# A change to a kernel

A Trainium2 kernel in raw Bass. Each change is traced through the code before it is run; then its result is given, and at the end why.

## The inputs

From the reference program:

~~~python
D_MODEL = 1024
BATCH = 1
SEQ = 512
DEPTH = 1
CHUNK = 64
CONV_DIM = D_MODEL // 2
CONV_WIDTH = 31
N_HEADS = 8
HEAD_DIM = 64
ATT_DIM = N_HEADS * HEAD_DIM
QBLOCK = 128
D_FF = ((8 * D_MODEL + 3 * 256 - 1) // (3 * 256)) * 256
EPS = 1e-6
IN_COLS = 2 * CONV_DIM + 3 * ATT_DIM + 2 * D_MODEL
MOBA_HEADS = D_MODEL // 128
MOBA_WIDTH = MOBA_HEADS * HEAD_DIM
DIFF_HEADS = D_MODEL // 256
DIFF_QK_WIDTH = DIFF_HEADS * 2 * HEAD_DIM
DIFF_VDIM = 2 * HEAD_DIM
DIFF_WIDTH = DIFF_HEADS * DIFF_VDIM
MIX_WIDTH = MOBA_WIDTH + DIFF_WIDTH
IN_WIDTH = 4 * MOBA_WIDTH + 2 * DIFF_QK_WIDTH + 2 * DIFF_WIDTH
MOBA_BLOCK = 256
MOBA_TOPK = 3
MOBA_QCHUNK = 32
DIFF_QBLOCK = 128
NORM_EPS = 1e-6
NEG_INF = -1e30
_drawn_inputs = setup_inputs
def setup_inputs(seed=0):
    out = dict(first_inputs(seed))
    for name, value in second_inputs(seed + 1).items():
        if name != "x":
            out[name + "_2"] = value
    return out
def setup_inputs(seed=0):
    import zlib
    import numpy as np
    out = dict(_drawn_inputs(seed))
    spreads = {}
    factors = {'conv_ln_b': 4.366,
     'b_conv_branch': 2.746,
     'norm_g_2': 7.524,
     'moba_q_norm_2': 8.0,
     'moba_k_norm_2': 8.0,
     'diff_q_norm_2': 8.0,
     'diff_k_norm_2': 8.0,
     'lambda_q1_2': 8.0,
     'lambda_k1_2': 6.279,
     'lambda_q2_2': 5.84,
     'lambda_k2_2': 8.0,
     'diff_subln_2': 8.0}
    for name, (base, spread) in spreads.items():
        noise = np.random.default_rng([zlib.crc32(name.encode()), seed]).standard_normal(out[name].shape)
        drawn = base * np.exp(spread * noise) if base else spread * noise
        out[name] = __import__('jax').numpy.asarray(drawn.astype(out[name].dtype))
    for name, factor in factors.items():
        out[name] = (out[name] * factor).astype(out[name].dtype)
    return out
~~~

## The kernel

This version passes the check below. Parts that the changes do not touch are left out, as marked.

~~~python
from contextlib import ExitStack
import numpy as np
import concourse.bass as bass
from concourse import mybir
F32 = mybir.dt.float32
F32R = mybir.dt.float32r
BF16 = mybir.dt.bfloat16
ALU = mybir.AluOpType
ACT = mybir.ActivationFunctionType
AX = mybir.AxisListType
P = 128
T = 512
D = 1024
KC = D // P
TB = T // P
CONV = 512
CC = CONV // P
# ... lines 18 to 21 left out
EPS = 1.0e-6
# ... lines 23 to 31 left out
VEC = {}
# ... lines 33 to 39 left out
class Steps:
    def __init__(self, eng, sem):
        self.eng, self.sem, self.base, self.k, self.i, self.per = eng, sem, 0, 0, None, 0
    def do(self, instruction):
        instruction.then_inc(self.sem, 1)
        self.k += 1
        return instruction
    def wait(self, back=0):
        n = self.base + self.k - back
        self.eng.wait_ge(self.sem, n if self.i is None else self.i * self.per + n)
# ... lines 50 to 53 left out
    def leave(self, rounds):
        assert self.k == self.per, f"{self.sem}: {self.k} steps in a round, not {self.per}"
        self.base += self.per * (self.first + rounds)
        self.i, self.k = None, 0
def two_layer_block(nc, xT, vecs, wstream, outT):
    with ExitStack() as ctx:
        at = {}
        top = [-(-nc.sbuf_base // 128) * 128]
        def place(name, shape, dt, offset=None):
            size = int(np.prod(shape[1:])) * (2 if dt == BF16 else 4)
            if offset is None:
                offset = top[0]
                top[0] += -(-size // 128) * 128
            at[name] = offset
            return nc.alloc_sbuf_tensor_at(name, shape, dt, offset=offset)
        def sem(name):
            return ctx.enter_context(nc.semaphore(name))
        ones = place("ones", [P, P], F32)
        ident = place("ident", [P, P], F32)
        head_sel = place("head_sel", [P, 62], F32)
# ... lines 74 to 82 stand in the diff
        b_hi = place("b_hi", [P, KC, T], F32R)
        b_lo = place("b_lo", [P, KC, T], F32R)
        w_raw = place("w_raw", [P, 4, UNIT], F32)
        w_hi = place("w_hi", [P, 2, UNIT], F32R)
        w_lo = place("w_lo", [P, 2, UNIT], F32R)
        vec = place("vec", [P, NVEC], F32)
        ident_bf = place("ident_bf", [P, P], BF16)
        mask_bf = place("mask_bf", [P, P], BF16)
        tri = place("tri", [P, P], F32R)
        neg_ones = place("neg_ones", [P, P], F32R)
        scale_row = place("scale_row", [P, T], F32)
        lam_prod = place("lam_prod", [P, 2, 64], F32, at["vec"] + 4 * VEC["conv_w"])
        arena = top[0]
        limit = nc.sbuf_usable_end
        def arena_map(start=arena):
            pos = [start]
            def put(name, shape, dt):
                size = int(np.prod(shape[1:])) * (2 if dt == BF16 else 4)
                t = place(name, shape, dt, pos[0])
# ... lines 102 to 151 left out
        put = arena_map(at["a_hi"])
# ... lines 153 to 156 left out
        r_exp3 = put("r_exp3", [P, TB, P], F32)
        put = arena_map()
        y_qk = put("y_qk", [P, 16, T], F32)
        v2_tok = put("v2_tok", [P, TB, 2 * CONV], F32)
        dist = put("dist", [P, T], F32)
        second = arena_map(at["dist"] + 4 * T)
        bias_h = place("bias_h", [P, T], F32, at["vec"] + 4 * VEC["lambdas"])
        assert at["bias_h"] + 4 * T <= at["scale_row"]
        att2 = second("att2", [P, 2, T], F32)
# ... lines 166 to 168 left out
        k2_lo = second("k2_lo", [P, T], F32R)
        v2_hi = second("v2_hi", [P, TB, P + 64], F32R)
        v2_lo = second("v2_lo", [P, TB, P + 64], F32R)
        s2 = second("s2", [P, 2, 1280], F32)
# ... lines 173 to 180 stand in the diff
        sel_t = place("sel_t", [P, 16, P], F32R, at["b_lo"] + 4 * 16 * P)
        put = arena_map(at["att2"])
        sq_q = put("sq_q", [P, 16, T], F32)
        put = arena_map(at["pt_hi"])
# ... lines 185 to 188 left out
        out_sb = place("out_sb", [P, KC, T], F32, at["y_qk"])
        ps = ctx.enter_context(nc.psum_tensor("ps", [P, 8, 512], F32))
        psf = ps[:, :, :].rearrange("p b n -> p (b n)")
        gain_loaded, vec_loaded, x_again = sem("gain_loaded"), sem("vec_loaded"), sem("x_again")
        x_loaded = [sem(f"x_loaded{n}") for n in range(KC)]
        half_loaded, half_hi, half_lo = sem("half_loaded"), sem("half_hi"), sem("half_lo")
        raw_loaded = [sem(f"raw_loaded{n}") for n in range(4)]
        hi_ready, lo_ready, units_done = sem("hi_ready"), sem("lo_ready"), sem("units_done")
        consts = sem("consts")
        tile_drained, conv_tiles, m1_ready, att_tiles = sem("tile_drained"), sem("conv_tiles"), sem("m1_ready"), sem("att_tiles")
        split_hi, split_lo = sem("split_hi"), sem("split_lo")
        sq_ready, acc_ready, stat_ready, var_ready, std_ready = (
            sem("sq_ready"), sem("acc_ready"), sem("stat_ready"), sem("var_ready"), sem("std_ready"))
        rexp_ready, row_ready, row_copied = sem("rexp_ready"), sem("row_ready"), sem("row_copied")
        sig_ready = sem("sig_ready")
        vec_step, act_step, pool_step = sem("vec_step"), sem("act_step"), sem("pool_step")
        stage_hi, stage_lo, vstage_hi, vstage_lo = sem("stage_hi"), sem("stage_lo"), sem("vstage_hi"), sem("vstage_lo")
        z_ready, ln_ready, sp_ready = sem("z_ready"), sem("ln_ready"), sem("sp_ready")
        sph_ready, spl_ready, r_ready = sem("sph_ready"), sem("spl_ready"), sem("r_ready")
        pah_ready, pal_ready, lo_clamped = sem("pah_ready"), sem("pal_ready"), sem("lo_clamped")
        av_ready, att_hi_done, att_drained = sem("av_ready"), sem("att_hi_done"), sem("att_drained")
        taps_done, mean_ready, conv_y, ln_var, ln_root = (
            sem("taps_done"), sem("mean_ready"), sem("conv_y"), sem("ln_var"), sem("ln_root"))
        conv_clamped, conv_sig, conv_act = sem("conv_clamped"), sem("conv_sig"), sem("conv_act")
        x_new, sel_ready, dist_ready = sem("x_new"), sem("sel_ready"), sem("dist_ready")
        ssq_ready, rows_var, rows_std, rows_ready = sem("ssq_ready"), sem("rows_var"), sem("rows_std"), sem("rows_ready")
# ... lines 215 to 222 stand in the diff
        out_read, raw_copied, dsq_ready, dss_ready, dvar_ready, drs_ready, d_final, att2_final, mixed_ready = (
            sem("out_read"), sem("raw_copied"), sem("dsq_ready"), sem("dss_ready"), sem("dvar_ready"),
            sem("drs_ready"), sem("d_final"), sem("att2_final"), sem("mixed_ready"))
        pool_held, gap_zeroed = sem("pool_held"), sem("gap_zeroed")
        stored = sem("stored")
        block = ctx.enter_context(nc.Block())
        def col(name, j=0, n=1):
            if isinstance(j, int):
                return vec[:, VEC[name] + j:VEC[name] + j + n]
            return vec[:, bass.ds(j + VEC[name], n)]
        def chunk(buf, j):
            if isinstance(j, int):
                return buf[:, j, :]
            return buf[:, bass.ds(j, 1), :].rearrange("p a n -> p (a n)")
        HEADS = 8
        Z_COL = (0, 512, 1024, 896)
# ... lines 239 to 247 left out
        LN_SQ = (q_raw[:, 0, :], k_raw[:, 0, :], q_raw[:, 1, :], k_raw[:, 1, :])
        ln_v, ln_t, ln_y = q_raw[:, 0, :], q_raw[:, 1, :], k_raw[:, 0, :]
        CONV_E = (q_raw[:, 0, :], q_raw[:, 1, :], k_raw[:, 1, :], k_raw[:, 0, :])
        S_COL = (896, 1024, 512, 0)
        P_COL = (0, 512, 1024, 896)
        CONSTS = 14
        OUT_BANK, PT_BANK, S_BANK, GATE_BANK = 0, 1, 4, 7
        W2_BANKS = (7, 5, 0, 1, 2, 3, 4, 6)
        def is_diff(c):
            return c % 2 == 0
        def chunk_of(c):
            return (4 if is_diff(c) else 0) + c // 2
        def tq_of(c, head=0):
# ... lines 261 to 271 stand in the diff
            def load_x(c):
                sp_eng.dma_start(resid[:, c, :], xT[:, c, :]).then_inc(x_loaded[c], 16)
            sp_eng.dma_start(vec[:, 0:KC], vecs[:, 0:KC]).then_inc(gain_loaded, 16)
            load_x(0)
# ... lines 276 to 301 left out
        def _(pe):
            def products(out, s_hi, s_lo, m_hi, m_lo, first=False, last=False):
                pe.matmul(out, s_hi, m_hi, start=first, stop=False, skip_group_check=True)
                pe.matmul(out, s_hi, m_lo, start=False, stop=False, skip_group_check=True)
                return pe.matmul(out, s_lo, m_hi, start=False, stop=last, skip_group_check=True)
            def unit_tile(n, slot, bank, m_hi, m_lo, chunks=KC, at_chunk=0, first=True, last=True, fresh=None, late=None, middle=None):
                pe.wait_ge(lo_ready, n + 1)
                for c in range(chunks):
# ... lines 310 to 316 left out
                    mm = products(ps[:, bank, :], w_hi[:, slot, w], w_lo[:, slot, w],
# ... lines 318 to 325 left out
            def total(acc, n):
                pe.wait_ge(acc_ready, n)
                for b in range(TB):
                    mm = pe.matmul(ps[:, 6, b:b + 1], acc[:, 0, b * P:(b + 1) * P], ones[:, 0:1],
# ... lines 330 to 334 left out
            def first_four(u0, t0, m_hi, m_lo, x_hi, x_lo, fresh):
# ... lines 336 to 338 left out
                def piece(k, c):
                    mm = products(ps[:, FIRST_BANKS[k], :], *weights(k, c), m_hi[:, c, :], m_lo[:, c, :],
# ... lines 341 to 353 left out
            def spread(r_exp, q):
                pe.wait_ge(rexp_ready, q + 1)
                for b in range(TB):
                    mm = pe.matmul(ps[:, 7, b * P:(b + 1) * P], r_exp[:, b, :], ident[:, :], start=True, stop=True)
                mm.then_inc(row_ready, 1)
            def token_tiles(u0):
                for u in range(4):
                    pe.wait_ge(lo_ready, u0 + u + 1)
                    for kk in range(2):
                        c = 2 * u + kk
                        for b in range(TB):
                            tok = slice(b * P, (b + 1) * P)
                            w = slice(kk * 512, (kk + 1) * 512)
                            mm = products(ps[:, b, :], a_hi[:, c, tok], a_lo[:, c, tok],
# ... lines 368 to 370 left out
            for c in range(KC):
# ... lines 372 to 375 left out
                mm = products(ps[:, 0, :], w_hi[:, 0, w], w_lo[:, 0, w], a_hi[:, c, :], a_lo[:, c, :],
# ... lines 377 to 386 left out
            def scores(h):
                c, rows = h // 2, slice(64 * (h % 2), 64 * (h % 2) + 64)
# ... lines 389 to 395 left out
                for o in Z_COL:
                    mm = pe.matmul(z[:, o:o + P], ident_bf[:, :], mask_bf[:, :], start=False, stop=False, skip_group_check=True)
                mm.then_inc(z_ready, 1)
            def suffix_sums(h):
# ... lines 400 to 405 left out
                for j in range(TB):
                    for j2 in range(j + 1, TB):
                        o = Z_COL[j] + (j2 - j) * P
                        width = (TB - j2) * P
                        for parts in (sp_hi, sp_lo):
                            mm = pe.matmul(z[:, o:o + width], neg_ones[:, :], parts[:, Z_COL[j2]:Z_COL[j2] + width],
                                           start=False, stop=False, skip_group_check=True)
                mm.then_inc(r_ready, 1)
            def weighted_values(h):
# ... lines 415 to 424 left out
                for j in range(TB):
                    w = slice(Z_COL[j], Z_COL[j] + (TB - j) * P)
                    mm = products(ps[:, 7, j * P:T], v_hi[:, j, :], v_lo[:, j, :], pa_hi[:, w], pa_lo[:, w], first=j == 0)
# ... lines 428 to 437 left out
            def half_tile(n, side, bank, m_hi, m_lo, at_chunk, chunks=range(CC)):
                for c in chunks:
                    w = slice((side * CC + c) * P, (side * CC + c + 1) * P)
                    mm = products(ps[:, bank, :], w_hi[:, n % 2, w], w_lo[:, n % 2, w], m_hi[:, at_chunk + c, :], m_lo[:, at_chunk + c, :],
# ... lines 442 to 451 left out
            def conv_mean():
                pe.wait_ge(taps_done, 1)
                pe.wait_ge(tile_drained, CREDIT + T_G + 6)
                for c in range(CC):
                    mm = pe.matmul(ps[:, 0, :], ones[:, :], conv_acc[:, c, :], start=c == 0, stop=c == CC - 1)
                mm.then_inc(mean_ready, 1)
            def conv_square_sum():
                pe.wait_ge(att_drained, 1)
                for c in range(CC):
                    pe.wait_ge(sq_ready, KC + c + 1)
                    mm = pe.matmul(ps[:, 7, :], ones[:, :], LN_SQ[c], start=c == 0, stop=c == CC - 1)
# ... lines 463 to 547 left out
            for j in range(16):
                pe.wait_ge(sq_ready, 5 * KC + CC + j + 1)
                mm = pe.matmul(ps[0:32, 4, :], head_sel[:, 30 - 2 * j:62 - 2 * j], sq_q[:, j, :],
                               start=j == 0, stop=j == 15)
            mm.then_inc(ssq_ready, 1)
            def value_piece(u0, n, rows=False):
# ... lines 554 to 556 left out
                w = slice(kk * 512, (kk + 1) * 512)
                for b in range(TB):
                    tok = slice(b * P, (b + 1) * P)
                    mm = products(ps[:, b, :], a_hi[:, n, tok], a_lo[:, n, tok], w_hi[:, u % 2, w], w_lo[:, u % 2, w],
                                  first=n == 0, last=n == KC - 1)
                    if kk and b == TB - 1:
                        mm.then_inc(units_done, 1)
                    if rows:
                        norm_row(4 * n + b)
            def norm_row(n):
                if n >= 2:
                    pe.wait_ge(nb_used, n - 1)
                j, bank = NORM_ORDER[n], 6 + n % 2
# ... lines 570 to 576 stand in the diff
                if hd:
                    pe.wait_ge(s2_biased, 4 * hd)
                for b in (3, 2, 0, 1):
                    o = S_BANK * 512 + S_COL[b]
                    width = (b + 1) * P
                    tok = slice(b * P, (b + 1) * P)
                    mm = products(psf[:, o:o + width], q2_hi[rows, tok], q2_lo[rows, tok],
                                  k2_hi[rows, 0:width], k2_lo[rows, 0:width], first=b != 0)
# ... lines 585 to 591 stand in the diff
                    for b in range(j, TB):
                        src = S_COL[b] + j * P
                        o = PT_BANK * 512 + P_COL[j] + (b - j) * P
                        mm = pe.transpose(psf[:, o:o + P], s2[:, head, src:src + P], ident[:, :])
# ... lines 596 to 615 stand in the diff
                    pe.wait_ge(lo_ready, U_G2 + c + 1)
                for k in range(4 * half, 4 * half + 4):
                    w = slice(k * P, (k + 1) * P)
                    mm = products(ps[:, GATE_BANK, :], w_hi[:, c % 2, w], w_lo[:, c % 2, w], a_hi[:, k, :], a_lo[:, k, :],
                                  first=k == 0)
                if half:
# ... lines 622 to 628 stand in the diff
                    j = W2_ORDER[n]
                    w = slice(j * P, (j + 1) * P)
                    mm = products(ps[:, W2_BANKS[t], :], w_hi[:, t % 2, w], w_lo[:, t % 2, w], b_hi[:, j, :], b_lo[:, j, :],
                                  first=n == 0, last=n == KC - 1)
                if last == KC:
                    mm.then_inc(units_done, 1)
# ... lines 635 to 641 left out
            for n in range(KC):
                value_piece(U_V2 + 4, n, rows=n < 4)
# ... lines 644 to 651 left out
            for c in range(0, KC, 2):
                more = c + 2 < KC
# ... lines 654 to 657 left out
                if more:
# ... lines 659 to 661 left out
                if more:
# ... lines 663 to 665 left out
                if not more:
# ... lines 667 to 670 left out
                if more:
                    gate_half(c + 2, 0)
                    scores2(c + 3, 0)
                else:
# ... lines 675 to 686 stand in the diff
        @block.scalar
        def _(act):
            A = Steps(act, act_step)
            def split_weights(n4, k, width=UNIT):
# ... lines 691 to 693 left out
                act.activation(w_hi[:, k % 2, 0:width], w_raw[:, k, 0:width], ACT.Copy).then_inc(hi_ready, 1)
            def ahead(n4, k, width=UNIT):
                split_weights(n4 if k < 2 else n4 + 1, (k + 2) % 4, width)
            def std(q):
                act.wait_ge(var_ready, q + 1)
                act.activation(ncol[:, 0, :], ps[:, 6, TB:2 * TB], ACT.Sqrt).then_inc(std_ready, 1)
            def split_first(u, k, hi):
                act.wait_ge(raw_loaded[k], (u // 4 + 1) * 16)
                act.activation(hi, w_raw[:, k, :], ACT.Copy).then_inc(hi_ready, 1)
            def split_next(u, k):
                act.wait_ge(raw_loaded[k], (u // 4 + 2) * 16)
                act.wait_ge(units_done, u + k + 1)
                act.activation(w_hi[:, k, :], w_raw[:, k, :], ACT.Copy).then_inc(hi_ready, 1)
            def row(q, dst):
                act.wait_ge(row_ready, q + 1)
                act.activation(dst[:, :], ps[:, 7, :], ACT.Copy).then_inc(row_copied, 1)
# ... lines 710 to 774 left out
            def head_out(h):
                rows = slice(64 * (h % 2), 64 * (h % 2) + 64)
# ... lines 777 to 931 left out
            def square_q(j, k):
                act.wait_ge(tile_drained, j + (CREDIT + T_Q2 + 1))
                act.activation(chunk(sq_q, j), chunk(y_qk, j), ACT.Square).then_inc(sq_ready, 1)
# ... lines 935 to 948 left out
            def stage_qk2(c):
                act.wait_ge(nb_used, 2 * c + 2)
                if c:
                    act.wait_ge(s2_ready, 2 * c)
                j = chunk_of(c)
                act.activation(q2_hi[:, :], y_qk[:, j, :], ACT.Copy).then_inc(qk2_hi, 1)
# ... lines 955 to 971 stand in the diff
                act.wait_ge(pt_ready, tq + 1)
                if tq:
                    act.wait_ge(av2_ready, tq)
                act.activation(pt_hi[:, :], psf[:, PT_BANK * 512:PT_BANK * 512 + 1280], ACT.Copy).then_inc(pth_ready, 1)
            def gate_sigmoid(c):
                e = gate_e[:, chunk_of(c), :]
                act.wait_ge(gate_clamped, c + 1)
                A.do(act.activation(e, e, ACT.Exp, scale=-1.0))
                A.wait()
                A.do(act.activation(e, e, ACT.Ln, bias=1.0))
                A.wait()
                act.activation(e, e, ACT.Exp, scale=-1.0).then_inc(gate_sig, 1)
            def square_out(c):
                act.wait_ge(raw_copied, c // 2 + 1)
# ... lines 986 to 999 stand in the diff
            split_unit(U_V2 + 2)
            act.wait_ge(rows_ready, 1)
            act.wait_ge(rows_zeroed, 2)
            act.activation(rows_hi[0:32, :], ps[0:32, 5, :], ACT.Copy).then_inc(rows_hi_ready, 1)
# ... lines 1004 to 1013 stand in the diff
            stage_qk2(1)
            for c in range(0, KC, 2):
                more = c + 2 < KC
# ... lines 1017 to 1019 left out
                if c:
                    exponentials(c, 1)
                    gate_sigmoid(c - 1)
                    stage_v2(c)
# ... lines 1024 to 1026 left out
                if more:
# ... lines 1028 to 1030 left out
                stage_v2(c + 1)
# ... lines 1032 to 1035 left out
                if more:
# ... lines 1037 to 1048 left out
        def _(dve):
            V = Steps(dve, vec_step)
            def ts(out, in0, s1, op0, s2_=None, op1=None):
                if op1 is None:
                    return dve.tensor_scalar(out, in0, s1, None, op0)
                return dve.tensor_scalar(out, in0, s1, s2_, op0, op1)
            def tt(out, in0, in1, op):
                return dve.tensor_tensor(out, in0, in1, op)
# ... lines 1057 to 1089 left out
            def add_square(sq, n_sq, c):
                dve.wait_ge(sq_ready, n_sq + c + 1)
                V.wait()
                add = V.do if c < KC - 1 else (lambda x: x.then_inc(acc_ready, 1))
# ... lines 1094 to 1112 left out
            def some_taps(first, last):
                for n in range(first, last):
                    c, k = n // TAPS, n % TAPS
                    src, w = u_pad[:, c, k:k + T], col("conv_w", n)
# ... lines 1117 to 1130 left out
            def glu_drain(n):
                dst = glu_b if n % 2 else glu_a
# ... lines 1133 to 1136 left out
            def qk_drain(n):
                dst = k_raw if n % 2 else q_raw
                drain(dst[:, n // 2, :], None, U_QK + n, QK_BANKS[n % 2])
            def gate_drain(g):
                dst = g_lo8[:, g, :] if g < KC else g_hi8[:, g - KC, :]
# ... lines 1142 to 1159 left out
            def head_low(h):
                rows = slice(64 * (h % 2), 64 * (h % 2) + 64)
# ... lines 1162 to 1296 left out
            def new_residual(q, src, sq, n_sq, gain_post, gain_next, dst_hi, dst_lo, n_hi, r_exp):
# ... lines 1298 to 1303 left out
                for c in range(KC):
                    V.do(tt(src[:, c, :], src[:, c, :], ps[:, 7, :], ALU.mult))
                    V.wait()
                    dve.scalar_tensor_tensor(out=resid[:, c, :], in0=src[:, c, :], scalar=col(gain_post, c),
                                             in1=resid[:, c, :], op0=ALU.mult, op1=ALU.add).then_inc(x_new, 1)
# ... lines 1309 to 1318 left out
            def up_pairs(i, banks):
                for kk in range(2):
# ... lines 1321 to 1324 left out
                    dve.wait_ge(tile_drained, i * 4 + (CREDIT + T_UP + 2 * kk + 2))
                    tt(up_h[:, kk, :], up_u[:, kk, :], up_s[:, kk, :], ALU.mult).then_inc(x_new, 1)
                    dve.wait_ge(split_hi, i * 2 + (3 * KC + CC + kk + 1))
                    low(chunk(h_lo, j), up_h[:, kk, :], chunk(h_hi, j)).then_inc(split_lo, 1)
# ... lines 1329 to 1336 stand in the diff
            V.wait()
            V.do(ts(small[:, 4:5], small[:, 4:5], -LAMBDA_INIT, ALU.add))
            copy_tiles(ffo, sq_f, 3 * KC + CC)
            new_residual(3, ffo, sq_f2, 4 * KC + CC, "g_ffn_post", "g_2", a_hi, a_lo, 3 * KC + CC + FC, r_exp3)
            for k in range(4):
                drain(y_qk[:, k, :], None, U_Q2 + k, FIRST_BANKS[k])
            with dve.Fori(1, 4) as i:
                for k in range(4):
                    drain(chunk(y_qk, i * 4 + k), None, i * 4 + (U_Q2 + k), k)
            dve.wait_ge(ssq_ready, 1)
            rows_v, rows_u = ps[0:32, 5, :], ps[0:32, 4, :]
            ts(rows_v, rows_u, 1.0 / 64, ALU.mult, EPS, ALU.add).then_inc(rows_var, 1)
            dve.wait_ge(rows_std, 1)
            V.do(dve.reciprocal(rows_y[:, :], rows_t[:, :]))
            V.wait()
            V.do(tt(rows_u, rows_v, rows_y[:, :], ALU.mult))
            V.wait()
            V.do(dve.scalar_tensor_tensor(out=rows_u, in0=rows_u, scalar=-0.5, in1=rows_y[:, :], op0=ALU.mult, op1=ALU.mult))
            V.wait()
            dve.scalar_tensor_tensor(out=rows_v, in0=rows_u, scalar=1.5, in1=rows_y[:, :], op0=ALU.add, op1=ALU.mult
# ... lines 1357 to 1359 left out
            def drain_values(u0, at_col):
                dve.wait_ge(units_done, u0 + 4)
                for n in range(TB):
                    ts(v2_tok[:, n, at_col:at_col + CONV], ps[:, n, :], ncol[:, 2, n:n + 1], ALU.mult).then_inc(tile_drained, 1)
            drain_values(U_V2, CONV)
            gains = [small[:, 5:6]] * 4 + [small[:, 6:7]] * 4 + [col("moba_k")] * 4 + [col("diff_k")] * 4
            for n, j in enumerate(NORM_ORDER):
                dve.wait_ge(nb_ready, n + 1)
# ... lines 1368 to 1374 stand in the diff
            def biased(c, head):
                hd = 2 * c + head
                V.wait()
                dve.wait_ge(s2_ready, hd + 1)
                if c:
                    dve.wait_ge(pt_ready, tq_of(c - 1, head) + 1)
                V.do(dve.memset(small[:, 24:25], 0.0))
# ... lines 1382 to 1411 stand in the diff
            def gate2_drain(c):
# ... lines 1413 to 1486 stand in the diff
                tt(out_sb[:, t, :], ps[:, W2_BANKS[t], :], resid[:, t, :], ALU.add).then_inc(tile_drained, 1)
        @block.gpsimd
        def _(pool):
            def low_weights(n4, k, width=UNIT):
# ... lines 1491 to 1495 left out
            pool.memset(ones[:, :], 1.0).then_inc(consts, 1)
            pool.memset(ident[:, :], 0.0).then_inc(consts, 1)
# ... lines 1498 to 1503 left out
            for m in (ident, ident_bf):
                pool.affine_select(out=m[:, :], in_=m[:, :], compare_op=ALU.not_equal, fill=1.0, base=0,
                                   pattern=[[-1, P]], channel_multiplier=1).then_inc(consts, 1)
            pool.affine_select(out=mask_bf[:, :], in_=mask_bf[:, :], compare_op=ALU.is_gt, fill=NEG, base=0,
                               pattern=[[1, P]], channel_multiplier=-1).then_inc(consts, 1)
            pool.affine_select(out=tri_f[:, :], in_=tri_f[:, :], compare_op=ALU.is_ge, fill=0.0, base=0,
# ... lines 1510 to 1518 stand in the diff
            pool.memset(head_sel[0:64, 30:31], 1.0).then_inc(consts, 1)
            pool.wait_ge(consts, 13)
            pool.memset(head_sel[64:P, 31:32], 1.0).then_inc(consts, 1)
            pool.wait_ge(consts, 14)
# ... lines 1523 to 1538 left out
            def conv_clamp(c):
                pool.wait_ge(conv_y, CC + c + 1)
                pool.tensor_scalar(CONV_E[c], conv_acc[:, c, :], col("ln_b", c), -80.0, ALU.add, ALU.max).then_inc(conv_clamped, 1)
# ... lines 1542 to 1611 left out
            def hold():
                held.wait()
                held.do(pool.tensor_tensor(small[:, 28:29], small[:, 26:27], small[:, 27:28], ALU.add))
            def low_of(out, in0, high):
                return pool.tensor_tensor(out, in0, high.bitcast(F32), ALU.subtract)
            def stage_qk(c):
                j = chunk_of(c)
                for n, (dst, src, hi) in enumerate(((q2_lo, j, q2_hi), (k2_lo, KC + j, k2_hi))):
                    pool.wait_ge(qk2_hi, 2 * c + n + 1)
                    hold()
                    low_of(dst[:, :], y_qk[:, src, :], hi[:, :]).then_inc(qk2_lo, 1)
            def stage_v(c):
# ... lines 1624 to 1633 stand in the diff
                pool.tensor_scalar(gate_e[:, j, :], gate_g[:, j, :], -80.0, None, ALU.max).then_inc(gate_clamped, 1)
            def gate_silu(c):
                j = chunk_of(c)
                pool.wait_ge(gate_sig, c + 1)
                pool.tensor_tensor(gate_e[:, j, :], gate_g[:, j, :], gate_e[:, j, :], ALU.mult).then_inc(gate_act, 1)
            def gated_out(c):
                pool.wait_ge(gate_act, c + 1)
                pool.wait_ge(d_final, c // 2 + 1)
                pool.tensor_tensor(att2[:, 0, :], att2[:, 0, :], gate_e[:, chunk_of(c), :], ALU.mult).then_inc(att2_final, 1)
            def mixed_low(c):
                j = chunk_of(c)
                pool.wait_ge(split_hi, 4 * KC + CC + FC + c + 1)
# ... lines 1646 to 1651 stand in the diff
            stage_v(0)
            low_unit(U_V2 + 6)
            low_unit(U_V2 + 7)
# ... lines 1655 to 1658 left out
            for c in range(2, KC, 2):
                more = c + 2 < KC
# ... lines 1661 to 1673 left out
                if more:
# ... lines 1675 to 1720 left out
def kernel(**inputs):
# ... lines 1722 to 1724 left out
    def rows(x):
# ... lines 1726 to 1728 left out
    both = [np.concatenate([a[n][0], a[n][0]])[:, None] for n in ("moba_q_norm_2", "moba_k_norm_2", "diff_q_norm_2", "diff_k_norm_2")]
# ... lines 1730 to 1746 left out
~~~

## The check

Each version is built for the chip and then run in the instruction-level simulator with its race detector on. The run must end, and the outputs must be finite and agree with the reference within bounds. A version can fail by a data race, a semaphore race, a deadlock, NaN or inf, wrong values, a read of memory that it has not written, or a refusal by the build. The simulator fills memory that was never written with NaN and refuses most reads of bytes that still belong to an earlier tile.

## Change 1, to the kernel above

~~~diff
--- before.py
+++ after.py
@@ -74,9 +74,9 @@
         ncol = place("ncol", [P, 4, 4], F32)
         small = place("small", [P, 32], F32)
         smax = place("smax", [P, 2, 4], F32)
-        neg_max = place("neg_max", [P, 2, 4], F32)
-        den = place("den", [P, 2, 4], F32)
-        rden = place("rden", [P, 2, 4], F32)
+        fac = place("fac", [P, 4], F32)
+        den = place("den", [P, 2, 2, 4], F32)
+        rden = place("rden", [P, 4], F32)
         resid = place("resid", [P, KC, T], F32)
         a_hi = place("a_hi", [P, KC, T], F32R)
         a_lo = place("a_lo", [P, KC, T], F32R)
@@ -173,8 +173,11 @@
         pt_hi = second("pt_hi", [P, 1280], F32R)
         pt_lo = second("pt_lo", [P, 1280], F32R)
         d_sq = place("d_sq", [P, T], F32, at["y_qk"] + 4 * T * 4)
-        d_v = place("d_v", [P, T], F32, at["y_qk"] + 4 * T * 12)
         d_y = place("d_y", [P, T], F32, at["y_qk"])
+        vd_hi = place("vd_hi", [P, TB, P], F32R, at["y_qk"] + 4 * T * 12)
+        vd_lo = place("vd_lo", [P, TB, 2 * CONV], F32R, at["v2_tok"])
+        rx_d = place("rx_d", [P, TB, P], F32, at["y_qk"] + 4 * T * 8)
+        rx_m = place("rx_m", [P, TB, P], F32, at["y_qk"] + 4 * T * 5)
         gate_g = place("gate_g", [P, KC, T], F32, at["b_lo"])
         gate_e = place("gate_e", [P, KC, T], F32, at["b_hi"])
         sel_f = place("sel_f", [P, 16, P], F32, at["b_lo"])
@@ -215,8 +218,9 @@
         rows_zeroed, rows_hi_ready, rows_split = sem("rows_zeroed"), sem("rows_hi_ready"), sem("rows_split")
         nb_ready, nb_used = sem("nb_ready"), sem("nb_used")
         lam_sum, lam_exp = sem("lam_sum"), sem("lam_exp")
-        s2_ready, s2_biased, max_ready, p2_exp, p2_norm = (
-            sem("s2_ready"), sem("s2_biased"), sem("max_ready"), sem("p2_exp"), sem("p2_norm"))
+        s2_ready, s2_biased, p2_exp, p2_joined = (
+            sem("s2_ready"), sem("s2_biased"), sem("p2_exp"), sem("p2_joined"))
+        rx_ready, row2_ready, row2_used = sem("rx_ready"), sem("row2_ready"), sem("row2_used")
         qk2_hi, qk2_lo, v2_hi_ready, v2_lo_ready = sem("qk2_hi"), sem("qk2_lo"), sem("v2_hi_ready"), sem("v2_lo_ready")
         pt_ready, pth_ready, ptl_ready, av2_ready = sem("pt_ready"), sem("pth_ready"), sem("ptl_ready"), sem("av2_ready")
         gate_clamped, gate_sig, gate_act = sem("gate_clamped"), sem("gate_sig"), sem("gate_act")
@@ -261,11 +265,18 @@
             return 3 * (c // 2) + (0 if is_diff(c) else 1 + head)
         W2_ORDER = tuple(chunk_of(c) for c in range(KC))
         NORM_ORDER = tuple(j for c in range(KC) for j in (chunk_of(c), KC + chunk_of(c)))
-        def value_parts(c, buf, src):
-            if is_diff(c):
-                return buf[:, :, 0:P], src
-            return (buf[:, :, :].rearrange("p b (h f) -> p b h f", f=64)[:, :, 0:3:2, :],
-                    src.rearrange("p b (h f) -> p b h f", f=64))
+        def half_of(c, head):
+            return head if is_diff(c) else 1 - head
+        def kind_of(c):
+            return 0 if is_diff(c) else 1
+        def chunk_values(c, buf):
+            j = chunk_of(c)
+            return buf[:, :, j * P:(j + 1) * P]
+        def by_heads(buf):
+            return buf.rearrange("p b (h f) -> p b h f", f=64)
+        spare = ps[:, 3:7:3, 256:512]
+        def halves(x):
+            return x.rearrange("p (h n) -> p h n", h=2)
         FIRST_BANKS = (4, 5, 2, 3)
         @block.sync
         def _(sp_eng):
@@ -570,7 +581,8 @@
                 pe.matmul(ps[:, bank, :], sel_t[:, j, :], rows_hi[:, :], start=True, stop=False)
                 pe.matmul(ps[:, bank, :], sel_t[:, j, :], rows_lo[:, :], start=False, stop=True).then_inc(nb_ready, 1)
             def scores2(c, head):
-                rows = slice(64 * head, 64 * head + 64)
+                at_row = 64 * half_of(c, head)
+                rows = slice(at_row, at_row + 64)
                 hd = 2 * c + head
                 if head == 0:
                     pe.wait_ge(qk2_lo, 2 * c + 2)
@@ -585,7 +597,10 @@
                 mm.then_inc(s2_ready, 1)
             def transposes(c, head=0):
                 tq = tq_of(c, head)
-                pe.wait_ge(p2_norm, tq + 1)
+                if is_diff(c):
+                    pe.wait_ge(p2_joined, c // 2 + 1)
+                else:
+                    pe.wait_ge(p2_exp, 2 * c + head + 1)
                 if tq:
                     pe.wait_ge(ptl_ready, tq)
                 for j in range(TB):
@@ -596,20 +611,31 @@
                 mm.then_inc(pt_ready, 1)
             def values2(c, head=0):
                 tq = tq_of(c, head)
-                cols = slice(64 * head, 64 * head + P)
+                at_col = 64 * half_of(c, head)
+                if is_diff(c):
+                    v_hi2, v_lo2 = vd_hi, chunk_values(c, vd_lo)
+                else:
+                    v_hi2, v_lo2 = v2_hi[:, :, at_col:at_col + P], v2_lo[:, :, at_col:at_col + P]
                 if head == 0:
                     pe.wait_ge(v2_lo_ready, c + 1)
                     if not is_diff(c):
-                        pe.wait_ge(gap_zeroed, c // 2 + 1)
-                    if c:
-                        pe.wait_ge(out_read, c)
+                        pe.wait_ge(gap_zeroed, 2)
+                        pe.wait_ge(raw_copied, c // 2 + 1)
+                    elif c:
+                        pe.wait_ge(out_read, c // 2)
                 pe.wait_ge(ptl_ready, tq + 1)
                 for j in range(TB):
                     width = (TB - j) * P
                     w = slice(P_COL[j], P_COL[j] + width)
-                    mm = products(ps[:, OUT_BANK, j * P:T], v2_hi[:, j, cols], v2_lo[:, j, cols],
+                    mm = products(ps[:, OUT_BANK, j * P:T], v_hi2[:, j, :], v_lo2[:, j, :],
                                   pt_hi[:, w], pt_lo[:, w], first=j == 0 and head == 0)
                 mm.then_inc(av2_ready, 1)
+            def den_rows(c):
+                pe.wait_ge(rx_ready, c + 1)
+                pe.wait_ge(d_final, c // 2 + 1)
+                for b in range(TB):
+                    mm = pe.transpose(spare[:, b // 2, b % 2 * P:(b % 2 + 1) * P], rx_m[:, b, :], ident[:, :])
+                mm.then_inc(row2_ready, 1)
             def gate_half(c, half):
                 if half == 0:
                     pe.wait_ge(tile_drained, CREDIT + T_G2 + c)
@@ -622,7 +648,16 @@
                     mm.then_inc(units_done, 1)
             def square_sum(c):
                 pe.wait_ge(dsq_ready, c // 2 + 1)
-                pe.matmul(ps[:, OUT_BANK, :], ones[:, :], d_sq[:, :], start=True, stop=True).then_inc(dss_ready, 1)
+                pe.wait_ge(rx_ready, c + 1)
+                if c:
+                    pe.wait_ge(row2_used, c // 2)
+                for n in range(2):
+                    pe.matmul(spare[:, n, :], ones[:, :], d_sq[:, n * 256:(n + 1) * 256], start=True, stop=False,
+                              skip_group_check=True)
+                    for b in range(2):
+                        mm = pe.matmul(spare[:, n, b * P:(b + 1) * P], rx_d[:, 2 * n + b, :], ident[:, :], start=False,
+                                       stop=b == 1, skip_group_check=True)
+                mm.then_inc(dss_ready, 1)
             def out_chunks(t, first, last):
                 for n in range(first, last):
                     pe.wait_ge(mixed_ready, n + 1)
@@ -675,12 +710,13 @@
                     pe.wait_ge(s2_biased, 4 * 16)
                     pe.wait_ge(lo_ready, U_W2 + 2)
                     out_chunks(1, 0, KC - 2)
+                den_rows(c + 1)
                 values2(c + 1, 1)
                 if more:
                     transposes(c + 2)
             out_chunks(0, KC - 2, KC)
             out_chunks(1, KC - 2, KC)
-            pe.wait_ge(out_read, KC)
+            pe.wait_ge(out_read, KC // 2)
             for t in range(2, KC):
                 pe.wait_ge(lo_ready, U_W2 + t + 1)
                 out_chunks(t, 0, KC)
@@ -955,17 +991,21 @@
                 act.activation(k2_hi[:, :], y_qk[:, KC + j, :], ACT.Copy).then_inc(qk2_hi, 1)
             def stage_v2(c):
                 act.wait_ge(tile_drained, CREDIT + T_V2 + (4 if is_diff(c) else 8))
-                if c:
-                    act.wait_ge(av2_ready, tq_of(c))
-                j = chunk_of(c)
-                dst, src = value_parts(c, v2_hi, v2_tok[:, :, j * P:(j + 1) * P])
-                act.activation(dst, src, ACT.Copy).then_inc(v2_hi_ready, 1)
+                if c == 0:
+                    act.wait_ge(qk2_lo, 2)
+                if c > 1:
+                    act.wait_ge(av2_ready, tq_of(c - 2, 1) + 1 if not is_diff(c) else tq_of(c - 2) + 1)
+                src = chunk_values(c, v2_tok)
+                if is_diff(c):
+                    act.activation(vd_hi[:, :, :], src, ACT.Copy).then_inc(v2_hi_ready, 1)
+                else:
+                    act.activation(by_heads(v2_hi[:, :, :])[:, :, 0:3:2, :], by_heads(src), ACT.Copy).then_inc(v2_hi_ready, 1)
             def exponentials(c, head):
-                act.wait_ge(max_ready, 2 * c + head + 1)
-                for b in (3, 2, 0, 1):
+                for n, b in enumerate((3, 2, 0, 1)):
+                    act.wait_ge(s2_biased, 4 * (2 * c + head) + n + 1)
                     w = slice(S_COL[b], S_COL[b] + (b + 1) * P)
-                    e = act.activation(s2[:, head, w], s2[:, head, w], ACT.Exp,
-                                       bias=neg_max[:, head, b:b + 1], accum_out=den[:, head, b:b + 1])
+                    e = act.activation(s2[:, head, w], s2[:, head, w], ACT.Exp, scale=-1.0,
+                                       bias=smax[:, head, b:b + 1], accum_out=den[:, kind_of(c), half_of(c, head), b:b + 1])
                 e.then_inc(p2_exp, 1)
             def high_probs(c, head=0):
                 tq = tq_of(c, head)
@@ -986,14 +1026,14 @@
                 act.activation(d_sq[:, :], att2[:, 0, :], ACT.Square).then_inc(dsq_ready, 1)
             def first_root(c):
                 act.wait_ge(dvar_ready, c // 2 + 1)
-                A.do(act.activation(d_y[:, :], d_v[:, :], ACT.Ln))
+                A.do(act.activation(halves(d_y[:, :]), spare, ACT.Ln))
                 A.wait()
                 act.activation(d_y[:, :], d_y[:, :], ACT.Exp, scale=-0.5).then_inc(drs_ready, 1)
             def high_mixed(c):
                 if is_diff(c):
                     act.wait_ge(att2_final, c // 2 + 1)
                 else:
-                    act.wait_ge(out_read, c + 1)
+                    act.wait_ge(out_read, c // 2 + 1)
                 act.activation(b_hi[:, chunk_of(c), :], att2[:, c % 2, :], ACT.Copy).then_inc(split_hi, 1)
             act.wait_ge(rows_var, 1)
             act.activation(rows_t[:, :], ps[0:32, 5, :], ACT.Sqrt).then_inc(rows_std, 1)
@@ -1004,10 +1044,10 @@
             act.preload_act_table_set("natural_log_exp_and_others")
             for n in (3, 4, 5):
                 split_unit(U_V2 + n)
-            stage_v2(0)
             stage_qk2(0)
             split_unit(U_V2 + 6)
             split_unit(U_V2 + 7)
+            stage_v2(0)
             split_unit(U_G2)
             exponentials(0, 0)
             exponentials(0, 1)
@@ -1329,8 +1369,8 @@
             up_pairs(0, FIRST_BANKS)
             with dve.Fori(1, FC // 2) as i:
                 up_pairs(i, range(4))
-            ts(small[:, 5:6], col("moba_q"), 0.125, ALU.mult)
-            ts(small[:, 6:7], col("diff_q"), 0.125, ALU.mult)
+            ts(small[:, 5:6], col("moba_q"), -0.125, ALU.mult)
+            ts(small[:, 6:7], col("diff_q"), -0.125, ALU.mult)
             ts(small[:, 7:8], col("subln"), 1.0 - LAMBDA_INIT, ALU.mult)
             dve.wait_ge(lam_exp, 1)
             V.do(tt(small[:, 4:5], small[:, 3:4], small[:, 2:3], ALU.subtract))
@@ -1368,7 +1408,7 @@
                 dve.scalar_tensor_tensor(out=y_qk[:, j, :], in0=ps[:, 6 + n % 2, :], scalar=gains[j], in1=y_qk[:, j, :],
                                          op0=ALU.mult, op1=ALU.mult).then_inc(nb_used, 1)
             def slopes(c, head=0):
-                n = 16 + c // 2 if is_diff(c) else 8 + 2 * (c // 2) + head
+                n = 9 + c if is_diff(c) else 7 + c
                 if 2 * c + head:
                     dve.wait_ge(s2_biased, 4 * (2 * c + head))
                 V.do(ts(bias_h[:, :], dist[:, :], small[:, n:n + 1], ALU.mult))
@@ -1382,30 +1422,37 @@
                 for b in (3, 2, 0, 1):
                     w = slice(S_COL[b], S_COL[b] + (b + 1) * P)
                     dve.tensor_tensor_reduce(out=s2[:, head, w], in0=psf[:, S_BANK * 512 + w.start:S_BANK * 512 + w.stop],
-                                             in1=bias_h[:, (3 - b) * P:T], scale=1.0, scalar=-3.0e38,
-                                             op0=ALU.add, op1=ALU.max,
+                                             in1=bias_h[:, (3 - b) * P:T], scale=1.0, scalar=3.0e38,
+                                             op0=ALU.add, op1=ALU.min,
                                              accum_out=smax[:, head, b:b + 1]).then_inc(s2_biased, 1)
-                dve.wait_ge(s2_biased, 4 * (hd + 1))
-                ts(neg_max[:, head, :], smax[:, head, :], -1.0, ALU.mult).then_inc(max_ready, 1)
-            def normalised(c, head):
-                dve.wait_ge(p2_exp, 2 * c + head + 1)
-                V.do(dve.reciprocal(rden[:, head, :], den[:, head, :]))
-                V.wait()
-                if is_diff(c) and head:
-                    V.do(ts(rden[:, 1, :], rden[:, 1, :], small[:, 4:5], ALU.mult))
-                    V.wait()
+            def joined(c):
+                dve.wait_ge(p2_exp, 2 * c + 2)
+                V.do(dve.reciprocal(rden[:, :], den[:, 0, 1, :]))
+                V.wait()
+                V.do(dve.scalar_tensor_tensor(out=fac[:, :], in0=rden[:, :], scalar=small[:, 4:5], in1=den[:, 0, 0, :],
+                                              op0=ALU.mult, op1=ALU.mult))
+                V.wait()
                 for b in (3, 2, 0, 1):
                     w = slice(S_COL[b], S_COL[b] + (b + 1) * P)
-                    r = rden[:, head, b:b + 1]
-                    if not is_diff(c):
-                        x = ts(s2[:, head, w], s2[:, head, w], r, ALU.mult)
-                    elif head == 0:
-                        V.do(ts(s2[:, 0, w], s2[:, 0, w], r, ALU.mult))
-                    else:
-                        x = dve.scalar_tensor_tensor(out=s2[:, 0, w], in0=s2[:, 1, w], scalar=r, in1=s2[:, 0, w],
-                                                     op0=ALU.mult, op1=ALU.add)
-                if not is_diff(c) or head:
-                    x.then_inc(p2_norm, 1)
+                    x = dve.scalar_tensor_tensor(out=s2[:, 0, w], in0=s2[:, 1, w], scalar=fac[:, b:b + 1], in1=s2[:, 0, w],
+                                                 op0=ALU.mult, op1=ALU.add)
+                x.then_inc(p2_joined, 1)
+            def den_small(c):
+                dve.wait_ge(p2_exp, 2 * c + 2)
+                if is_diff(c):
+                    V.do(dve.scalar_tensor_tensor(out=den[:, 0, 0, :], in0=den[:, 0, 0, :], scalar=P * EPS, in1=den[:, 0, 0, :],
+                                                  op0=ALU.mult, op1=ALU.mult))
+                else:
+                    V.do(dve.reciprocal(den[:, 1, :, :], den[:, 1, :, :]))
+            def den_spread(c):
+                V.wait()
+                dve.wait_ge(qk2_lo, 4 if is_diff(c) else 6)
+                if is_diff(c):
+                    r = den[:, 0, 0, :].rearrange("p (b o) -> p b o", o=1).to_broadcast([P, TB, P])
+                    dve.tensor_copy(rx_d[:, :, :], r).then_inc(rx_ready, 1)
+                else:
+                    r = den[:, 1, :, :].rearrange("p h (b o) -> p b h o", o=1).to_broadcast([P, TB, 2, 64])
+                    dve.tensor_copy(by_heads(rx_m[:, :, :]), r).then_inc(rx_ready, 1)
             def low_probs(c, head=0):
                 dve.wait_ge(pth_ready, tq_of(c, head) + 1)
                 low(pt_lo[:, :], psf[:, PT_BANK * 512:PT_BANK * 512 + 1280], pt_hi[:, :]).then_inc(ptl_ready, 1)
@@ -1413,74 +1460,75 @@
                 dve.wait_ge(units_done, U_G2 + c + 1)
                 tt(gate_g[:, chunk_of(c), :], ps[:, GATE_BANK, :], scale_row[:, :], ALU.mult).then_inc(tile_drained, 1)
             def gated(c):
-                dve.wait_ge(gate_act, c + 1)
+                dve.wait_ge(row2_used, c // 2 + 1)
                 dve.wait_ge(av2_ready, tq_of(c, 1) + 1)
                 if c > 1:
                     dve.wait_ge(mixed_ready, c - 1)
                 tt(att2[:, 1, :], ps[:, OUT_BANK, :], gate_e[:, chunk_of(c), :], ALU.mult).then_inc(out_read, 1)
+            def gate_row(c):
+                g = halves(gate_e[:, chunk_of(c), :])
+                dve.wait_ge(gate_act, c + 1)
+                dve.wait_ge(row2_ready, c // 2 + 1)
+                tt(g, spare, g, ALU.mult).then_inc(row2_used, 1)
             def raw_out(c):
                 dve.wait_ge(av2_ready, tq_of(c) + 1)
                 if c:
                     dve.wait_ge(mixed_ready, c - 1)
                 dve.tensor_copy(att2[:, 0, :], ps[:, OUT_BANK, :]).then_inc(raw_copied, 1)
-                V.do(dve.memset(v2_hi[:, :, 64:P].bitcast(F32), 0.0))
-                dve.memset(v2_lo[:, :, 64:P].bitcast(F32), 0.0).then_inc(gap_zeroed, 1)
             def variance(c):
                 dve.wait_ge(dss_ready, c // 2 + 1)
-                ts(d_v[:, :], ps[:, OUT_BANK, :], 1.0 / P, ALU.mult, EPS, ALU.add).then_inc(dvar_ready, 1)
-                dve.wait_ge(dvar_ready, c // 2 + 1)
-                dve.memset(small[:, 25:26], 0.0).then_inc(out_read, 1)
+                ts(spare, spare, 1.0 / P, ALU.mult).then_inc(dvar_ready, 1)
             def root(c):
                 dve.wait_ge(drs_ready, c // 2 + 1)
                 V.do(tt(d_sq[:, :], d_y[:, :], d_y[:, :], ALU.mult))
                 V.wait()
-                V.do(dve.scalar_tensor_tensor(out=d_sq[:, :], in0=d_sq[:, :], scalar=-0.5, in1=d_v[:, :],
+                V.do(dve.scalar_tensor_tensor(out=spare, in0=halves(d_sq[:, :]), scalar=-0.5, in1=spare,
                                               op0=ALU.mult, op1=ALU.mult))
                 V.wait()
-                V.do(dve.scalar_tensor_tensor(out=d_y[:, :], in0=d_sq[:, :], scalar=1.5, in1=d_y[:, :],
+                V.do(dve.scalar_tensor_tensor(out=spare, in0=spare, scalar=1.5, in1=halves(d_y[:, :]),
                                               op0=ALU.add, op1=ALU.mult))
                 V.wait()
-                dve.scalar_tensor_tensor(out=att2[:, 0, :], in0=att2[:, 0, :], scalar=small[:, 7:8], in1=d_y[:, :],
+                a = halves(att2[:, 0, :])
+                dve.scalar_tensor_tensor(out=a, in0=a, scalar=small[:, 7:8], in1=spare,
                                          op0=ALU.mult, op1=ALU.mult).then_inc(d_final, 1)
             dve.wait_ge(dist_ready, 2)
             slopes(0)
             biased(0, 0)
             biased(0, 1)
             drain_values(U_V2 + 4, 0)
-            normalised(0, 0)
-            normalised(0, 1)
-            slopes(1, 0)
+            joined(0)
+            den_small(0)
             biased(1, 0)
+            den_spread(0)
             low_probs(0)
             for c in range(0, KC, 2):
                 more = c + 2 < KC
                 slopes(c + 1, 1)
-                normalised(c + 1, 0)
                 biased(c + 1, 1)
                 if more:
                     slopes(c + 2)
                 gate2_drain(c)
                 raw_out(c)
+                low_probs(c + 1, 0)
                 if more:
                     biased(c + 2, 0)
-                normalised(c + 1, 1)
-                low_probs(c + 1, 0)
-                if more:
-                    normalised(c + 2, 0)
+                den_small(c + 1)
+                den_spread(c + 1)
                 variance(c)
                 gate2_drain(c + 1)
                 if more:
                     biased(c + 2, 1)
-                    root(c)
+                root(c)
                 low_probs(c + 1, 1)
                 if more:
-                    normalised(c + 2, 1)
-                    slopes(c + 3, 0)
+                    joined(c + 2)
+                    den_small(c + 2)
+                gate_row(c + 1)
+                if more:
                     biased(c + 3, 0)
-                else:
-                    root(c)
                 gated(c + 1)
                 if more:
+                    den_spread(c + 2)
                     low_probs(c + 2)
             for t in range(KC):
                 dve.wait_ge(units_done, U_W2 + t + 1)
@@ -1510,9 +1558,7 @@
                                pattern=[[-1, P]], channel_multiplier=1).then_inc(consts, 1)
             pool.memset(u_pad[:, :, 0:TAPS - 1], 0.0)
             for h in range(8):
-                pool.memset(small[:, 8 + h:9 + h], 2.0 ** -(h + 1))
-            for h in range(4):
-                pool.memset(small[:, 16 + h:17 + h], 2.0 ** (-2 * (h + 1)))
+                pool.memset(small[:, 8 + h:9 + h], -2.0 ** -(h + 1))
             pool.wait_ge(consts, 11)
             pool.tensor_copy(tri[:, :], tri_f[:, :]).then_inc(consts, 1)
             pool.wait_ge(consts, 12)
@@ -1624,10 +1670,12 @@
                 j = chunk_of(c)
                 pool.wait_ge(v2_hi_ready, c + 1)
                 hold()
-                src = v2_tok[:, :, j * P:(j + 1) * P]
-                dst, src_ = value_parts(c, v2_lo, src)
-                high, _ = value_parts(c, v2_hi, src)
-                low_of(dst, src_, high).then_inc(v2_lo_ready, 1)
+                src = chunk_values(c, v2_tok)
+                if is_diff(c):
+                    low_of(chunk_values(c, vd_lo), src, vd_hi[:, :, :]).then_inc(v2_lo_ready, 1)
+                else:
+                    low_of(by_heads(v2_lo[:, :, :])[:, :, 0:3:2, :], by_heads(src),
+                           by_heads(v2_hi[:, :, :])[:, :, 0:3:2, :]).then_inc(v2_lo_ready, 1)
             def gate_clamp(c):
                 j = chunk_of(c)
                 pool.wait_ge(tile_drained, CREDIT + T_G2 + c + 1)
@@ -1646,6 +1694,9 @@
                 hold()
                 low_of(b_lo[:, j, :], att2[:, c % 2, :], b_hi[:, j, :]).then_inc(mixed_ready, 1)
             held.do(pool.memset(small[:, 26:28], 0.0))
+            pool.wait_ge(ssq_ready, 1)
+            pool.memset(v2_hi[:, :, 64:P].bitcast(F32), 0.0).then_inc(gap_zeroed, 1)
+            pool.memset(v2_lo[:, :, 64:P].bitcast(F32), 0.0).then_inc(gap_zeroed, 1)
             for n in range(2, 6):
                 low_unit(U_V2 + n)
             stage_qk(0)
~~~

### Trace

1. Hunks in order.
   - `neg_max` becomes `fac`; `den` gets [2,2,4]; `rden` [4].
   - `d_v` goes. `vd_hi` (y_qk chunk 12), `vd_lo` (on `v2_tok`), `rx_d` (chunk 8), `rx_m` (chunk 5) appear.
   - `max_ready`, `p2_norm` go; `p2_joined`, `rx_ready`, `row2_ready`, `row2_used` come.
   - `spare` is columns 256:512 of banks 3 and 6.
   - PE: head order reversed for odd c; `transposes`, `values2`, `den_rows`, `square_sum` get new waits; `out_read` now counts 4.
   - ACT: `stage_v2` moved and rewritten; Exp with scale -1; Ln from `spare`.
   - DVE: negative gains, min instead of max, `joined`, `den_small`, `den_spread`, `gate_row`, new loop order.
   - Pool: negative slopes; gap memsets after `ssq_ready`; `stage_v`.

2. Signs. q gains are -0.125, slopes `-2.0 ** -(h + 1)`, so s2 holds the negated score, a mask term included. `op1=ALU.min` gives m = -max. Exp(scale -1, bias m) is exp(s - max). The algebra is right.

3. Slopes. `biased(1, 0)` runs with no `slopes(1, 0)` before it. Is the bias stale? `half_of(1,0)` = 1, which needs column 8+1 = 9; `slopes(0)` loaded 9+0 = 9. For c=3 the need is 11, and `slopes(2)` gives 11. Half 0 needs 7+c: 8 at c=1, 14 at c=7, as `slopes(c + 1, 1)` gives. Old diff slope 2^(-2(c/2+1)) is column 9+c. The missing call is deliberate reuse of an equal slope.

4. `smax`, `s2` and `den` reuse. Exponentials wait `4 * (2 * c + head) + n + 1`, in the same b order as the producer. `biased(c+1, head)` waits `pt_ready` for chunk c, whose transposes waited for `p2_joined` or `p2_exp`, so ACT has finished with `smax`. `den[:,1]` is rewritten by exponentials(c+3,0), which waits for `biased(c+3,0)`, queued after `den_spread(c+1)`; `den[:,0]` is alike. VectorE's queue is strict FIFO.

5. Math of the norm. `fac` is -lambda·den1/den2, so the joined probabilities are den1 times the true ones. `square_sum` adds d_sq sums plus P·EPS·den1² per token (`rx_d` stationary against `ident` puts tokens on columns), and 1/P yields mean + EPS·den1². Scaling by its inverse root cancels den1. Odd chunks: reciprocal den, head-major in `rx_m`, transposed to feature rows, multiplied into the gate. Values agree.

6. Overlay order. Chunk 12 is k of c=0; `stage_v2(0)` waits `qk2_lo` 2. Chunk 8 is k of c=1; `den_spread` waits 4. Chunk 5 is q of c=2; `den_spread(1)` waits 6. `vd_lo` is written in place over `v2_tok` after `v2_hi_ready`, columns 512 up, while the other values drain into 0:512. `rx_d` is rewritten by `den_spread(c+2)` after `variance(c)` saw `dss_ready`; `rx_m` after `gate_row` saw `row2_ready`. `out_sb` over chunk 5 comes later than that.

7. Gap zeros. `v2_hi` lies under `sq_q`; the Pool memsets wait `ssq_ready`, which PE raises after its last read. Diff chunks now use `vd_hi`, so nothing spoils columns 64:128. PE waits `gap_zeroed` 2, one per memset. ACT's later `stage_v2(1)` comes after its `rows_ready` wait. Closed.

8. Startup. Does Pool `stage_v(0)` before `low_unit(U_V2 + 6)` block ACT's split of 6 and 7, now ahead of `stage_v2(0)`? Splits 6 and 7 take slots freed by units 4 and 5, whose low halves Pool made in `range(2, 6)`. `stage_v2(0)` then needs four V2 drains and `qk2_lo` 2, which `stage_qk(0)` gives. The chain runs.

9. Loop waits, c=0. DVE: `den_spread(1)` needs `qk2_lo` 6, but `biased(2,0)` just before it needed scores of c=2, hence the same count. PE `square_sum(0)` needs `rx_ready` 1, given before the loop. `den_rows(1)` needs `rx_ready` 2 and `d_final` 1; `root(0)` follows `biased(2,1)`, whose scores stand before `scores2(c + 3, 0)` on PE. `gate_row(1)` needs `gate_act` 2; ACT reaches `gate_sigmoid(1)` after exponentials(2,1), which needs only `biased(2,1)`. c=2: `square_sum` waits `row2_used` 1, raised in the previous round. c=6: `root(6)`, `gate_row(7)`, `gated(7)` give `out_read` 4 = `KC // 2`.

10. `low_probs(c + 1, 0)` now precedes `biased(c + 2, 0)`. Would ACT sit in exponentials(c+2,0) before making `pth_ready`? That order is in left-out lines. On PE, `biased(c+2,0)` already needed `pt_ready` of (c+1,0), so transposes come before dependent scores.

11. OUT_BANK. Odd head 0 waits `raw_copied` c//2+1; even c waits `out_read` c//2 from `gated` alone; variance left bank 0. W2 on banks 3 and 6 (t=5, 7) waits `out_read` 4, and `gated(7)` itself waited `row2_used` 4.

12. `spare` bytes. PE → `dss_ready` → scale → `dvar_ready` → ACT Ln → `drs_ready` → root's writes → `d_final` → `den_rows` → `row2_ready` → `gate_row` → `row2_used` → next `square_sum`. The byte chain is complete. Each DVE operation has one PSUM input: `in1=spare` with `d_sq`, `in0=spare` with `d_y`, `spare` with `att2`.

13. Bank sharing. `S_COL[1]` = 1024 puts scores in bank 6 columns 0:256; `P_COL[2]` = 1024 puts transposes in bank 3 columns 0:256. Can another engine be in bank 6 during Ln? After `variance(c)`, DVE runs `gate2_drain(c+1)` and `biased(c+2,1)`, reading bank 6, while `first_root(c)` reads `spare` in it. Only `dvar_ready` precedes both; no printed line orders them. The Trainium skill's PSUM page counts two engines in one bank and quadrant as a collision even at disjoint columns, reads included. Bytes never overlap. Whether the check's detector works by bank or by bytes is not stated.

14. Accumulation bits. A `start=True` in bank 6 clears the whole bank's bits on PE in order. Score triples and each bank's three `square_sum` matmuls are issued contiguously, so no open group loses its bits; cleared bits leave data intact.

15. Weighing. The byte order, counts, slopes and algebra all close. Two doubts remain: the half-bank sharing of step 13, a real chip hazard that counts only if the detector works by bank, and the hidden ACT order in step 10. The riskiest new access is Ln on `spare`; its bytes are closed by `act.wait_ge(dvar_ready, c // 2 + 1)`. The forecast is a pass, with a bank conflict the likeliest alternative.

Verdict before the run: it passes the check (chance of passing: 66 in 100).

### Result

The version failed with a data race.

~~~text
PsumBankConflict: PSUM bank conflict (core 0): PE WRITE(ps) and the earlier Activation READ(ps) both use PSUM bank 3, partitions 0-31, and nothing orders them: the earlier instruction is Activation instruction #444 and engine PE is only synchronized with Activation instructions through #443.
Prior Instruction I-5553 : ACT Activation wait:S[av2_ready]>=1 out=[dt.float32r@pt_hi_128_set:[[1280, 128], [1, 1280]]] in=[dt.float32@ps_set+512:[[4096, 128], [1, 1280]], 0, 1, 0] func=ActivationFunctionType.Copy  update:S[pth_ready]++1
Current Instruction I-3547 :  PE Matmult wait:S[rx_ready]>=1 out=[dt.float32@ps_set+1792:[[4096, 128], [1, 256]]] in=[dt.float32@d_sq_130_set:[[512, 128], [1, 256]], dt.float32@ones_49_set:[[128, 128], [1, 128]]] start_tensor_calc=True stop_tensor_calc=False tile_size=(128, 128) tile_position=(0, 0) 
~~~

## Why change 1 failed

Another version passed the same check. Against the failing version:

~~~diff
--- before.py
+++ after.py
@@ -176,6 +176,7 @@
         d_y = place("d_y", [P, T], F32, at["y_qk"])
         vd_hi = place("vd_hi", [P, TB, P], F32R, at["y_qk"] + 4 * T * 12)
         vd_lo = place("vd_lo", [P, TB, 2 * CONV], F32R, at["v2_tok"])
+        d_v = place("d_v", [P, T], F32, at["y_qk"] + 4 * T * 13)
         rx_d = place("rx_d", [P, TB, P], F32, at["y_qk"] + 4 * T * 8)
         rx_m = place("rx_m", [P, TB, P], F32, at["y_qk"] + 4 * T * 5)
         gate_g = place("gate_g", [P, KC, T], F32, at["b_lo"])
@@ -274,9 +275,6 @@
             return buf[:, :, j * P:(j + 1) * P]
         def by_heads(buf):
             return buf.rearrange("p b (h f) -> p b h f", f=64)
-        spare = ps[:, 3:7:3, 256:512]
-        def halves(x):
-            return x.rearrange("p (h n) -> p h n", h=2)
         FIRST_BANKS = (4, 5, 2, 3)
         @block.sync
         def _(sp_eng):
@@ -599,6 +597,8 @@
                 tq = tq_of(c, head)
                 if is_diff(c):
                     pe.wait_ge(p2_joined, c // 2 + 1)
+                    if c:
+                        pe.wait_ge(row2_used, c // 2)
                 else:
                     pe.wait_ge(p2_exp, 2 * c + head + 1)
                 if tq:
@@ -620,7 +620,7 @@
                     pe.wait_ge(v2_lo_ready, c + 1)
                     if not is_diff(c):
                         pe.wait_ge(gap_zeroed, 2)
-                        pe.wait_ge(raw_copied, c // 2 + 1)
+                        pe.wait_ge(dvar_ready, c // 2 + 1)
                     elif c:
                         pe.wait_ge(out_read, c // 2)
                 pe.wait_ge(ptl_ready, tq + 1)
@@ -632,9 +632,9 @@
                 mm.then_inc(av2_ready, 1)
             def den_rows(c):
                 pe.wait_ge(rx_ready, c + 1)
-                pe.wait_ge(d_final, c // 2 + 1)
+                pe.wait_ge(ptl_ready, tq_of(c, 1) + 1)
                 for b in range(TB):
-                    mm = pe.transpose(spare[:, b // 2, b % 2 * P:(b % 2 + 1) * P], rx_m[:, b, :], ident[:, :])
+                    mm = pe.transpose(ps[:, PT_BANK, b * P:(b + 1) * P], rx_m[:, b, :], ident[:, :])
                 mm.then_inc(row2_ready, 1)
             def gate_half(c, half):
                 if half == 0:
@@ -649,14 +649,10 @@
             def square_sum(c):
                 pe.wait_ge(dsq_ready, c // 2 + 1)
                 pe.wait_ge(rx_ready, c + 1)
-                if c:
-                    pe.wait_ge(row2_used, c // 2)
-                for n in range(2):
-                    pe.matmul(spare[:, n, :], ones[:, :], d_sq[:, n * 256:(n + 1) * 256], start=True, stop=False,
-                              skip_group_check=True)
-                    for b in range(2):
-                        mm = pe.matmul(spare[:, n, b * P:(b + 1) * P], rx_d[:, 2 * n + b, :], ident[:, :], start=False,
-                                       stop=b == 1, skip_group_check=True)
+                pe.matmul(ps[:, OUT_BANK, :], ones[:, :], d_sq[:, :], start=True, stop=False, skip_group_check=True)
+                for b in range(TB):
+                    mm = pe.matmul(ps[:, OUT_BANK, b * P:(b + 1) * P], rx_d[:, b, :], ident[:, :], start=False,
+                                   stop=b == TB - 1, skip_group_check=True)
                 mm.then_inc(dss_ready, 1)
             def out_chunks(t, first, last):
                 for n in range(first, last):
@@ -1026,7 +1022,7 @@
                 act.activation(d_sq[:, :], att2[:, 0, :], ACT.Square).then_inc(dsq_ready, 1)
             def first_root(c):
                 act.wait_ge(dvar_ready, c // 2 + 1)
-                A.do(act.activation(halves(d_y[:, :]), spare, ACT.Ln))
+                A.do(act.activation(d_y[:, :], d_v[:, :], ACT.Ln))
                 A.wait()
                 act.activation(d_y[:, :], d_y[:, :], ACT.Exp, scale=-0.5).then_inc(drs_ready, 1)
             def high_mixed(c):
@@ -1466,10 +1462,10 @@
                     dve.wait_ge(mixed_ready, c - 1)
                 tt(att2[:, 1, :], ps[:, OUT_BANK, :], gate_e[:, chunk_of(c), :], ALU.mult).then_inc(out_read, 1)
             def gate_row(c):
-                g = halves(gate_e[:, chunk_of(c), :])
+                g = gate_e[:, chunk_of(c), :]
                 dve.wait_ge(gate_act, c + 1)
                 dve.wait_ge(row2_ready, c // 2 + 1)
-                tt(g, spare, g, ALU.mult).then_inc(row2_used, 1)
+                tt(g, ps[:, PT_BANK, :], g, ALU.mult).then_inc(row2_used, 1)
             def raw_out(c):
                 dve.wait_ge(av2_ready, tq_of(c) + 1)
                 if c:
@@ -1477,20 +1473,18 @@
                 dve.tensor_copy(att2[:, 0, :], ps[:, OUT_BANK, :]).then_inc(raw_copied, 1)
             def variance(c):
                 dve.wait_ge(dss_ready, c // 2 + 1)
-                ts(spare, spare, 1.0 / P, ALU.mult).then_inc(dvar_ready, 1)
+                ts(d_v[:, :], ps[:, OUT_BANK, :], 1.0 / P, ALU.mult).then_inc(dvar_ready, 1)
             def root(c):
                 dve.wait_ge(drs_ready, c // 2 + 1)
                 V.do(tt(d_sq[:, :], d_y[:, :], d_y[:, :], ALU.mult))
-                V.wait()
-                V.do(dve.scalar_tensor_tensor(out=spare, in0=halves(d_sq[:, :]), scalar=-0.5, in1=spare,
+                V.do(dve.scalar_tensor_tensor(out=d_y[:, :], in0=att2[:, 0, :], scalar=small[:, 7:8], in1=d_y[:, :],
                                               op0=ALU.mult, op1=ALU.mult))
-                V.wait()
-                V.do(dve.scalar_tensor_tensor(out=spare, in0=spare, scalar=1.5, in1=halves(d_y[:, :]),
-                                              op0=ALU.add, op1=ALU.mult))
-                V.wait()
-                a = halves(att2[:, 0, :])
-                dve.scalar_tensor_tensor(out=a, in0=a, scalar=small[:, 7:8], in1=spare,
-                                         op0=ALU.mult, op1=ALU.mult).then_inc(d_final, 1)
+                V.wait(back=1)
+                V.do(dve.scalar_tensor_tensor(out=d_sq[:, :], in0=d_sq[:, :], scalar=-0.5, in1=d_v[:, :],
+                                              op0=ALU.mult, op1=ALU.mult))
+                V.wait()
+                dve.scalar_tensor_tensor(out=att2[:, 0, :], in0=d_sq[:, :], scalar=1.5, in1=d_y[:, :],
+                                         op0=ALU.add, op1=ALU.mult).then_inc(d_final, 1)
             dve.wait_ge(dist_ready, 2)
             slopes(0)
             biased(0, 0)
~~~

`spare = ps[:, 3:7:3, 256:512]` takes the upper halves of banks 3 and 6. `high_probs` reads `psf[:, PT_BANK * 512:PT_BANK * 512 + 1280]`, elements 512 to 1791: banks 1, 2 and columns 0:256 of bank 3. The first `square_sum` matmul writes 256 columns from element 1792, the rest of bank 3. No byte is shared; the bank is.

The copy's `av2_ready>=1` marks it as tq 1, chunk 1 head 0. `square_sum(0)` waits only for `dsq_ready` and `rx_ready`. Neither follows that copy: PE is synchronized through Activation #443, and the copy is #444. The deciding rule, that two engines may not use one bank and partition quadrant unordered, is shown by the message and stated by the PSUM page.

The repair cures it. Sums go to `OUT_BANK`, and `values2` holds the next write for `dvar_ready`. `d_v` returns to SBUF, so Ln and root leave PSUM. `den_rows` moves to `PT_BANK` after `ptl_ready`, and the next diff chunk's `transposes` wait for `row2_used`. The kernel before the change was protected because its `square_sum` wrote bank 0.

A chip is harmed if the two overlap: the Trainium skill measured TensorE writes against ScalarE reads colliding at disjoint columns, with error 1004 and wrong read data.

The trace in hindsight. Step 13 reached the hazard and then dropped it: "Whether the check's detector works by bank or by bytes is not stated." The check's text indeed does not state it, but the PSUM page gives the rule by bank, so bytes alone could not close it. The step also computed that `P_COL[2]` puts transposes in bank 3 but tested only bank 6. Listing bank 3's users would have set ACT's `high_probs` and DVE's `low_probs` against a `square_sum` that waits for neither `pth_ready` nor `ptl_ready`. PE's exact issue order is in left-out lines, so the reported pair was a strong suspicion rather than a proof.

Step 12 called the byte chain complete, which was true but the wrong unit. Step 15 then ranked the hazard below a pass. Step 13's own pair, Ln on `spare` against `biased` in bank 6, is not the pair reported; the passing version lacks it, since Ln reads `d_v`.

To carry over. When a change parks data in the unused columns of a PSUM bank, list every engine that touches that bank and demand an ordering wait for each pair, because disjoint columns of one bank and quadrant still collide.
